# A change to a kernel

A Trainium2 kernel in Tile. Each change is traced through the code before it is run; then its result is given, and at the end why.

## The inputs

From the reference program:

~~~python
D_MODEL = 1024
BATCH = 1
SEQ = 512
DEPTH = 2
SB_HEADS = 4
SB_HEAD_DIM = 128
SB_WIDTH = SB_HEADS * SB_HEAD_DIM
SB_BLOCK = 128
SSM_D_INNER = 3 * D_MODEL // 2
SSM_HEAD_DIM = 64
SSM_HEADS = SSM_D_INNER // SSM_HEAD_DIM
SSM_GROUPS = 8
SSM_STATE = 128
SSM_CONV = 4
SSM_CHUNK = 128
SSM_CONV_DIM = SSM_D_INNER + 2 * SSM_GROUPS * SSM_STATE
FFN_HIDDEN = 2816
NORM_EPS = 1e-6
DT_MIN = 1e-3
DT_MAX = 1e-1
IN_WIDTH = 3 * SB_WIDTH + SSM_D_INNER + SSM_CONV_DIM + SSM_HEADS + 2 * D_MODEL
IN_SPLITS = (
    SB_WIDTH,
    2 * SB_WIDTH,
    3 * SB_WIDTH,
    3 * SB_WIDTH + SSM_D_INNER,
    3 * SB_WIDTH + SSM_D_INNER + SSM_CONV_DIM,
    3 * SB_WIDTH + SSM_D_INNER + SSM_CONV_DIM + SSM_HEADS,
    3 * SB_WIDTH + SSM_D_INNER + SSM_CONV_DIM + SSM_HEADS + D_MODEL,
)
kernel_name = "hybrid_stickbreaking_mamba2_macaron"
_drawn_inputs = setup_inputs
def setup_inputs(seed: int = 0) -> dict:
    key = jax.random.key(seed)
    ks = jax.random.split(key, 24)
    def dense(k, shape, fan_in):
        return jax.random.normal(k, shape, jnp.float32) * (fan_in ** -0.5)
    def gain(k, width):
        return 1.0 + 0.02 * jax.random.normal(k, (DEPTH, width), jnp.float32)
    dt = jnp.exp(jax.random.uniform(ks[8], (DEPTH, SSM_HEADS), jnp.float32,
                                    minval=math.log(DT_MIN), maxval=math.log(DT_MAX)))
    dt_bias = dt + jnp.log(-jnp.expm1(-dt))
    a_log = jnp.log(jax.random.uniform(ks[9], (DEPTH, SSM_HEADS), jnp.float32, minval=1.0, maxval=16.0))
    return {
        "x": jax.random.normal(ks[0], (BATCH, SEQ, D_MODEL), jnp.float32),
        "ffn1_norm": gain(ks[1], D_MODEL),
        "ffn1_w_up": dense(ks[2], (DEPTH, D_MODEL, 2 * FFN_HIDDEN), D_MODEL),
        "ffn1_w_down": dense(ks[3], (DEPTH, FFN_HIDDEN, D_MODEL), FFN_HIDDEN),
        "mix_norm": gain(ks[4], D_MODEL),
        "w_in": dense(ks[5], (DEPTH, D_MODEL, IN_WIDTH), D_MODEL),
        "conv_w": dense(ks[6], (DEPTH, SSM_CONV, SSM_CONV_DIM), SSM_CONV),
        "conv_b": 0.02 * jax.random.normal(ks[7], (DEPTH, SSM_CONV_DIM), jnp.float32),
        "dt_bias": dt_bias,
        "a_log": a_log,
        "d_skip": 1.0 + 0.02 * jax.random.normal(ks[10], (DEPTH, SSM_HEADS), jnp.float32),
        "ssm_norm": gain(ks[11], SSM_D_INNER),
        "w_branch_sb": dense(ks[12], (DEPTH, SB_WIDTH, D_MODEL), SB_WIDTH),
        "w_branch_ssm": dense(ks[13], (DEPTH, SSM_D_INNER, D_MODEL), SSM_D_INNER),
        "w_out": dense(ks[14], (DEPTH, D_MODEL, D_MODEL), D_MODEL),
        "ffn2_norm": gain(ks[15], D_MODEL),
        "ffn2_w_up": dense(ks[16], (DEPTH, D_MODEL, 2 * FFN_HIDDEN), D_MODEL),
        "ffn2_w_down": dense(ks[17], (DEPTH, FFN_HIDDEN, D_MODEL), FFN_HIDDEN),
        "final_norm": 1.0 + 0.02 * jax.random.normal(ks[18], (D_MODEL,), jnp.float32),
    }
def setup_inputs(seed=0):
    import zlib
    import numpy as np
    out = dict(_drawn_inputs(seed))
    spreads = {}
    factors = {'ffn1_norm': 4.034,
     'conv_b': 2.958,
     'd_skip': 7.104,
     'ssm_norm': 4.299,
     'ffn2_norm': 5.583,
     'final_norm': 2.906}
    for name, (base, spread) in spreads.items():
        noise = np.random.default_rng([zlib.crc32(name.encode()), seed]).standard_normal(out[name].shape)
        drawn = base * np.exp(spread * noise) if base else spread * noise
        out[name] = __import__('jax').numpy.asarray(drawn.astype(out[name].dtype))
    for name, factor in factors.items():
        out[name] = (out[name] * factor).astype(out[name].dtype)
    return out
~~~

## The kernel

This version passes the check below. Parts that the changes do not touch are left out, as marked.

~~~python
from contextlib import ExitStack
import concourse.bass as bass
import concourse.tile as tile
from concourse import mybir
from concourse.masks import make_identity
F32 = mybir.dt.float32
F32R = mybir.dt.float32r
I32 = mybir.dt.int32
AF = mybir.ActivationFunctionType
ALU = mybir.AluOpType
PSUM = bass.MemoryType.PSUM
DRAM = bass.MemoryType.DRAM
ENGINES = {mybir.EngineType.PE, mybir.EngineType.Activation, mybir.EngineType.DVE, mybir.EngineType.Pool}
P = 128
SEQ = 512
NT = SEQ // P
DM = 1024
KB = DM // P
DEPTH = 2
SBH = 4
SBW = SBH * P
DIN = 1536
GROUPS = 8
HPG = 3
HD = 64
GW = HPG * HD
HEADS = GROUPS * HPG
FFN = 2816
FB = FFN // P
SLICES = ((0, 8), (8, 16), (16, 22))
EPS = 1e-6
KCONV = 4
OFF_Q, OFF_K, OFF_V = 0, SBW, 2 * SBW
OFF_Z = 3 * SBW
OFF_X = OFF_Z + DIN
OFF_B = OFF_X + DIN
OFF_C = OFF_B + GROUPS * P
OFF_DT = OFF_C + GROUPS * P
OFF_GS = OFF_DT + HEADS
OFF_GM = OFF_GS + DM
G_FFN1, G_MIX, G_FFN2, G_FIN = 0, 8, 16, 24
G_SSM = 32
G_DTB = 44
G_ALOG = G_DTB + 1
G_D = G_ALOG + 1
NPAR = G_D + HEADS
GROUP_ORDER = (3, 4, 0, 1, 2)
EARLY = 6
GATE_AT = {1: "gs", 3: "gm"}
MERGE_ORDER = tuple(range(EARLY, KB)) + tuple(range(EARLY))
NCONV = GROUPS * 4 * (KCONV + 1)
def group_cols(g):
    x0, z0 = OFF_X + g * GW, OFF_Z + g * GW
    b0, c0 = OFF_B + g * P, OFF_C + g * P
    return (list(range(x0, x0 + GW)) + list(range(z0, z0 + GW))
            + list(range(b0, b0 + P)) + list(range(c0, c0 + P)))
def ssm_rows():
    rows = []
    for p in range(GROUPS // 2):
        a, b = 2 * p * GW, (2 * p + 1) * GW
        rows += list(range(a, a + P)) + list(range(b, b + P))
        rows += list(range(a + P, a + GW)) + list(range(b + P, b + GW))
    return rows
def qkv_order():
    yield from (("q", 0), ("k", 0), ("q", 1), ("k", 1), ("v", 0), ("v", 1))
    for h in range(2, SBH):
        yield from (("q", h), ("k", h), ("v", h))
        if h == SBH - 2:
            yield "dt", None
def unit_order(layer):
    def ffn(f):
        for s, (j0, j1) in enumerate(SLICES):
            for j in range(j0, j1):
                yield (layer, f, "gate", j), KB
                yield (layer, f, "up", j), KB
            for m in range(KB):
                yield (layer, f, "down", s, m), j1 - j0
    yield from ffn(1)
    for t, h in qkv_order():
        yield ((layer, "dt") if t == "dt" else (layer, t, h)), KB
    for g in range(GROUPS):
        for i, c in enumerate(GROUP_ORDER):
            yield (layer, "grp", g, c), KB
            if g < EARLY and i in GATE_AT:
                yield (layer, GATE_AT[i], g), KB
    for m in range(EARLY, KB):
        yield (layer, "gs", m), KB
        yield (layer, "gm", m), KB
    for m in MERGE_ORDER[:2]:
        yield (layer, "bsb", m), SBH
    for i, m in enumerate(MERGE_ORDER):
        yield (layer, "bssm", m, 0), 6
        yield (layer, "bssm", m, 1), 6
        if i + 2 < KB:
            yield (layer, "bsb", MERGE_ORDER[i + 2]), SBH
    for m in range(KB):
        yield (layer, "out", m), KB
    yield from ffn(2)
def all_units():
    table, off = {}, 0
    for layer in range(DEPTH):
        for key, n in unit_order(layer):
            table[key] = (off, n)
            off += n * P * P
    return table, off
class Builder:
    LOOK = 2
    AHEAD = 4
    PITCH = 5
    ROOM = 3
    SPARE = 2
    def __init__(self, ctx, tc, xT, wflat, par, taps, out):
        self.tc, self.nc = tc, tc.nc
        self.ctx = ctx
        self.xT, self.wflat, self.par, self.taps, self.out = xT, wflat, par, taps, out
        self.units, _ = all_units()
        self.keys = list(self.units)
        self.pos = 0
        self.raw, self.loaded = [], []
        self.count = 0
        self.side = []
        self.xd = None
    def name(self, s):
        self.count += 1
        return f"{s}_{self.count}"
    def t(self, pool, shape, tag, dtype=F32, bufs=None):
        return pool.tile(list(shape), dtype, tag=tag, name=self.name(tag), bufs=bufs)
    def spawn(self, gen, wait=0):
        self.side.append([gen, wait])
    def tick(self):
        for task in list(self.side):
            task[1] -= 1
            if task[1] <= 0:
                try:
                    task[1] = next(task[0])
                except StopIteration:
                    self.side.remove(task)
    def flush(self):
        while self.side:
            self.tick()
    def take(self, tag):
        while not self.room[tag]:
            yield 1
        self.room[tag] -= 1
        return self.t(self.mp, [P, SEQ], tag, bufs=self.ROOM)
    def give(self, *tags):
        for tag in tags:
            self.room[tag] += 1
    def fetch(self, i):
        off, n = self.units[self.keys[i]]
        raw = self.t(self.wraw, [P, KB * P], "wraw")
        self.nc.sync.dma_start(raw[:, :n * P], self.wflat[off:off + n * P * P].rearrange("(p f) -> p f", p=P))
        self.raw.append(raw)
    def convert(self, i):
        nc = self.nc
        key = self.keys[i]
        n = self.units[key][1] * P
        raw, self.raw[i] = self.raw[i], None
        hi = self.t(self.wsp, [P, KB * P], "whi", F32R)
        lo = self.t(self.wsp, [P, KB * P], "wlo", F32R)
        nc.scalar.copy(hi[:, :n], raw[:, :n])
        yield 2
        nc.vector.tensor_tensor(lo[:, :n], raw[:, :n], hi[:, :n].bitcast(F32), op=ALU.subtract)
        self.loaded[i] = (hi, lo)
    def ahead(self):
        last = len(self.keys) - 1
        while len(self.loaded) <= min(self.pos + self.LOOK, last):
            i = len(self.loaded)
            while len(self.raw) <= i:
                self.fetch(len(self.raw))
            self.loaded.append(None)
            self.spawn(self.convert(i))
        while len(self.raw) <= min(self.pos + self.AHEAD, last) and len(self.raw) - len(self.loaded) < 2:
            self.fetch(len(self.raw))
    def unit(self, *key):
        assert self.keys[self.pos] == key, (self.keys[self.pos], key)
        self.ahead()
        w = self.loaded[self.pos]
        assert w is not None, key
        self.loaded[self.pos] = None
        self.pos += 1
        return w
    def mm3(self, ps, a, b, start, stop, **kw):
        mm = self.nc.tensor.matmul
        mm(ps, a[0], b[0], start=start, stop=False, **kw)
        mm(ps, a[1], b[0], start=False, stop=False, **kw)
        mm(ps, a[0], b[1], start=False, stop=stop, **kw)
    def dense(self, ps, w, rhs, k0, k1, start=True, stop=True, each=None):
        for k in range(k0, k1):
            ks = slice((k - k0) * P, (k - k0 + 1) * P)
            self.mm3(ps, (w[0][:, ks], w[1][:, ks]), rhs[k], start and k == k0, stop and k == k1 - 1)
            if each is not None:
                next(each, None)
            self.tick()
    def product(self, rhs, *key):
        ps = self.t(self.pmm, [P, SEQ], "mm")
        self.dense(ps, self.unit(*key), rhs, 0, self.units[key][1])
        return ps
    def project(self, *key, swap=False, aside=False):
        ps = self.t(self.pa, [P, SEQ], "pa") if aside else self.t(self.pmm, [P, SEQ], "mm")
        w, normed = self.unit(*key), self.normed
        if swap and not normed and self.scaled_blocks >= KB // 2:
            new = []
            each = self.swapped(new)
            for _ in range(len(self.hx)):
                next(each)
            self.dense(ps, w, self.h, 0, KB, each=each)
            self.h, self.normed = new, True
        else:
            self.dense(ps, w, self.h, 0, KB)
        return ps, normed
    def swapped(self, new):
        nc = self.nc
        for k in range(KB):
            hi, lo = self.hx[k] if k < len(self.hx) else self.pair(self.hp, ("hhi", "hlo"))
            new.append((hi, lo))
            nc.scalar.copy(hi, self.tt[k])
            nc.vector.tensor_tensor(lo, self.tt[k], hi.bitcast(F32), op=ALU.subtract)
            yield
    def scale_blocks(self, gain):
        while self.rs is None:
            yield 1
        for k in range(KB):
            self.nc.vector.scalar_tensor_tensor(self.tt[k], self.x[k], gain[:, k:k + 1], self.rs,
                                                op0=ALU.mult, op1=ALU.mult)
            self.scaled_blocks = k + 1
            yield 1
    def open_norm(self, tiles, gain):
        self.tt, self.normed, self.scaled_blocks = tiles, False, 0
        self.spawn(self.scale_blocks(gain))
    def split(self, parts, src, scale=None):
        hi, lo = parts
        if scale is None:
            self.nc.scalar.copy(hi, src)
        else:
            self.nc.scalar.activation(hi, src, AF.Copy, scale=scale)
        yield 1
        if scale is None:
            self.nc.vector.tensor_tensor(lo, src, hi.bitcast(F32), op=ALU.subtract)
        else:
            self.nc.vector.scalar_tensor_tensor(lo, src, scale, hi.bitcast(F32), op0=ALU.mult, op1=ALU.subtract)
    def pair(self, pool, tags, shape=(P, SEQ)):
        return tuple(self.t(pool, shape, tag, F32R) for tag in tags)
    def opening_loads(self):
        nc, n = self.nc, KB * P // 2
        self.raw = [self.t(self.wraw, [P, KB * P], "wraw") for _ in range(2)]
        for half in range(2):
            hs = slice(half * n, half * n + n)
            for i, raw in enumerate(self.raw):
                off, _ = self.units[self.keys[i]]
                src = self.wflat[off:off + KB * P * P].rearrange("(p f) -> p f", p=P)
                nc.scalar.dma_start(raw[:, hs], src[:, hs])
        for m in range(KB):
            nc.sync.dma_start(self.x[m], self.xT[m])
    def opening(self, gain):
        nc, n = self.nc, 2 * P
        raws, w = self.raw, []
        self.raw, self.loaded = [None, None], [None, None]
        for _ in raws:
            w.append((self.t(self.wsp, [P, KB * P], "whi", F32R), self.t(self.wsp, [P, KB * P], "wlo", F32R)))
        ps = [self.t(self.pmm, [P, SEQ], "mm") for _ in raws]
        for k in range(KB):
            for i, (raw, (hi, lo)) in enumerate(zip(raws, w)):
                if k % 2 == 0:
                    cs = slice(k * P, k * P + n)
                    nc.scalar.copy(hi[:, cs], raw[:, cs])
                    nc.vector.tensor_tensor(lo[:, cs], raw[:, cs], hi[:, cs].bitcast(F32), op=ALU.subtract)
                if i == 0:
                    for _ in self.norm_split(k, gain):
                        pass
            ks, h = slice(k * P, k * P + P), self.h[k]
            for a, b in ((0, 0), (1, 0), (0, 1)):
                for p, parts in zip(ps, w):
                    nc.tensor.matmul(p, parts[a][:, ks], h[b], start=k + a + b == 0, stop=k == KB - 1 and b == 1)
            if k >= KB - 3 and k % 2:
                self.pos = k // 2 - 2
                self.ahead()
            self.tick()
            self.tick()
        self.pos = 2
        return ps
    def consts(self):
        nc = self.nc
        c = self.cst
        self.ident = c.tile([P, P], F32, name="ident")
        make_identity(nc, self.ident)
        self.ones = c.tile([P, P], F32, name="ones")
        nc.vector.memset(self.ones, 1.0)
        self.eps = c.tile([P, 1], F32, name="eps")
        nc.vector.memset(self.eps, EPS)
        self.nones = c.tile([P, P], F32R, name="nones")
        self.ntri = c.tile([P, P], F32R, name="ntri")
        with self.tc.tile_pool(name="cst_tmp", bufs=1, reuse_waits="tile") as tp:
            neg = tp.tile([P, P], F32, name="neg")
            nc.vector.memset(neg, -1.0)
            nc.vector.tensor_copy(self.nones, neg)
            tri = tp.tile([P, P], F32, name="tri")
# ... lines 298 to 300 left out
    def rsqrt_small(self, v, y):
        eng = self.nc.vector
        t = self.t(self.mp, v.shape, "gnt", bufs=1)
        eng.tensor_scalar(y.bitcast(I32), v.bitcast(I32), -0.5, 1597463007.0, op0=ALU.mult, op1=ALU.add)
        for _ in range(3):
            eng.scalar_tensor_tensor(t, y, -0.5, v, op0=ALU.mult, op1=ALU.mult)
            eng.tensor_tensor(t, t, y, op=ALU.mult)
            eng.scalar_tensor_tensor(y, t, 1.5, y, op0=ALU.add, op1=ALU.mult)
    def norm_start(self):
        self.h = []
        self.rs = None
    def norm_split(self, m, gain):
        nc, x = self.nc, self.x[m]
        hi, lo = self.pair(self.hp, ("hhi", "hlo"))
        nc.scalar.activation(hi, x, AF.Copy, scale=gain[:, m:m + 1])
        yield 1
        nc.vector.scalar_tensor_tensor(lo, x, gain[:, m:m + 1], hi.bitcast(F32), op0=ALU.mult, op1=ALU.subtract)
        self.h.append((hi, lo))
    def norm_square(self, m, last=False):
        nc, x = self.nc, self.x[m]
        if m == 0:
            self.acc = self.t(self.nrm, [P, SEQ], "acc")
            nc.scalar.activation(self.acc, x, AF.Square)
            return
        sq = self.t(self.nrm, [P, SEQ], "sq")
        nc.scalar.activation(sq, x, AF.Square)
        self.parts = [self.acc]
        if last and m == KB - 1:
            self.parts.append(sq)
            return
        yield 1
        eng = nc.gpsimd if self.pos > 2 and m < KB - 1 else nc.vector
        eng.tensor_tensor(self.acc, self.acc, sq, op=ALU.add)
    def norm_end(self, wait):
        nc = self.nc
        yield wait
        ps = self.t(self.ptr, [P, SEQ], "pt")
        for part in self.parts:
            nc.tensor.matmul(ps, self.ones, part, start=part is self.parts[0], stop=part is self.parts[-1])
        yield 3
        y, t = self.t(self.nrm, [P, SEQ], "rs"), self.t(self.nrm, [P, SEQ], "acc")
        v = self.t(self.nrm, [P, SEQ], "sq")
        nc.scalar.activation(y, ps, AF.Ln, scale=1.0 / DM, bias=self.eps)
        nc.scalar.activation(y, y, AF.Exp, scale=-0.5)
        nc.vector.tensor_scalar(v, ps, 1.0 / DM, EPS, op0=ALU.mult, op1=ALU.add)
        yield 2
        nc.vector.tensor_tensor(t, y, v, op=ALU.mult)
        nc.vector.scalar_tensor_tensor(t, t, -0.5, y, op0=ALU.mult, op1=ALU.mult)
        nc.vector.scalar_tensor_tensor(y, t, 1.5, y, op0=ALU.add, op1=ALU.mult)
        self.rs = y
    def scaled(self, r, ps, scale=None):
        nc = self.nc
        while self.rs is None:
            yield 1
        if scale is None:
            nc.vector.tensor_tensor(r, ps, self.rs, op=ALU.mult)
        else:
            nc.vector.scalar_tensor_tensor(r, ps, scale, self.rs, op0=ALU.mult, op1=ALU.mult)
    def gate(self, pg, g, normed):
        nc = self.nc
        if normed:
            nc.scalar.activation(g, pg, AF.Silu)
        else:
            yield from self.scaled(g, pg)
            yield 3
            nc.scalar.activation(g, g, AF.Silu)
            yield 1
            nc.gpsimd.tensor_tensor(g, g, self.rs, op=ALU.mult)
        self.gated[g.name] = True
        yield 1
    def up(self, pu, g, fp, ap, act):
        while not self.gated.pop(g.name, False):
            yield 1
        a = self.t(fp, [P, SEQ], "a")
        self.nc.vector.tensor_tensor(a, pu, g, op=ALU.mult)
        yield 1
        parts = self.pair(ap, ("act", "act"))
        yield from self.split(parts, a)
        act.append(parts)
    def down(self, pd, m, gain, last):
        x = self.x[m]
        self.nc.vector.scalar_tensor_tensor(x, pd, 0.5, x, op0=ALU.mult, op1=ALU.add)
        if last:
            yield from self.x_final(m, gain)
    def x_final(self, m, gain):
        x = self.x[m]
        yield 1
        if gain is not None:
            yield from self.norm_split(m, gain)
        else:
            self.xg.append(self.t(self.fin, [P, SEQ], "xg", bufs=KB))
        if m == 0:
            self.nc.scalar.preload_act_table_set("natural_log_exp_and_others")
        yield from self.norm_square(m, gain is None)
        if gain is None:
            self.nc.scalar.activation(self.xg[m], x, AF.Copy, scale=self.pars[0][:, G_FIN + m:G_FIN + m + 1])
        if self.xd is not None:
            self.nc.sync.dma_start(self.xd[m], x)
        if m == KB - 1:
            yield from self.norm_end(3)
    def ffn(self, layer, f, gain, gain_next):
        tc = self.tc
        with tc.tile_pool(name=f"act{layer}{f}", bufs=18, reuse_waits="tile") as ap, \
                tc.tile_pool(name=f"ffn{layer}{f}", bufs=3, reuse_waits="tile") as fp, \
                tc.tile_pool(name=f"hx{layer}{f}", bufs=self.SPARE, reuse_waits="tile") as hx, \
                tc.tile_pool(name=f"tt{layer}{f}", bufs=KB, reuse_waits="tile") as tp:
            self.hx = [self.pair(hx, ("xhi", "xlo")) for _ in range(self.SPARE)]
            self.gated = {}
            self.open_norm([self.t(tp, [P, SEQ], "tt") for _ in range(KB)], gain)
            for s, (j0, j1) in enumerate(SLICES):
                act = []
                last = s == len(SLICES) - 1
                for j in range(j0, j1):
                    g = self.t(fp, [P, SEQ], "g")
                    if self.pos == 0:
                        (pg, pu), normed = self.opening(gain), False
                        self.spawn(self.gate(pg, g, normed))
                    else:
                        pg, normed = self.project(layer, f, "gate", j)
                        self.spawn(self.gate(pg, g, normed))
                        pu, _ = self.project(layer, f, "up", j, swap=True)
                    self.spawn(self.up(pu, g, fp, ap, act))
                for m in range(KB):
                    ps = self.t(self.pmm, [P, SEQ], "mm")
                    self.dense(ps, self.unit(layer, f, "down", s, m), act, 0, j1 - j0)
                    if last and m == 0:
                        self.norm_start()
                        self.xd = self.t(self.dr, [KB, P, SEQ], "xd") if f == 1 else None
                    self.spawn(self.down(ps, m, gain_next, last))
    def dt_stage(self, layer, ps):
        nc, mp = self.nc, self.mp
        par = self.pars[layer]
        b = [slice(32 * i, 32 * i + 32) for i in range(4)]
        x = yield from self.take("raw")
        nc.vector.tensor_scalar(x, ps, par[:, G_DTB:G_DTB + 1], None, op0=ALU.add)
        restart = self.t(mp, [P, NT, P], "y", bufs=1)
        nc.gpsimd.memset(restart, 1.0)
        nc.gpsimd.memset(restart[:, :, 0:1], 0.0)
        yield 2
        u = yield from self.take("raw")
        nc.scalar.activation(u, x, AF.Abs)
        nc.scalar.activation(u, u, AF.Exp, scale=-1.0)
        yield 2
        w = yield from self.take("cv")
        dt = yield from self.take("cv")
        nc.vector.tensor_scalar(w, u, 1.0, None, op0=ALU.add)
        yield 1
        nc.scalar.activation(dt, w, AF.Ln)
        na = self.t(mp, [P, 1], "na", bufs=1)
        nc.scalar.activation(na, par[:, G_ALOG:G_ALOG + 1], AF.Exp)
        yield 1
        nc.vector.tensor_scalar(w, w, -1.0, None, op0=ALU.add)
        nc.vector.tensor_tensor(u, u, w, op=ALU.subtract)
        yield 1
        nc.vector.tensor_tensor(dt, dt, u, op=ALU.add)
        nc.vector.scalar_tensor_tensor(dt, x, 0.0, dt, op0=ALU.max, op1=ALU.add)
        nc.vector.tensor_scalar(na, na, -1.0, None, op0=ALU.mult)
# ... lines 458 to 488 left out
    def transposed(self, src, n=NT):
        pt = self.t(self.ptr, [P, SEQ], "pt")
        for c in range(n):
            cs = slice(c * P, (c + 1) * P)
            self.nc.tensor.transpose(pt[:, cs], src[:, cs], self.ident)
        return pt[:, :n * P].rearrange("p (c d) -> p c d", d=P)
    def qkv_parts(self, t, ps, normed, parts):
        scale = P ** -0.5 if t == "q" else None
        if normed and t != "v":
# ... lines 498 to 515 left out
        parts[t] = two
    def causal(self, ap, op):
        self.nc.gpsimd.affine_select(out=ap, in_=ap, pattern=[[1, P]], compare_op=op, fill=0.0,
                                     base=0, channel_multiplier=-1)
    def attention(self, h, parts):
        nc, mp = self.nc, self.mp
        while self.attention_on or "k" not in parts:
# ... lines 523 to 528 left out
        pzs, sps, ws, bufs, ready = {}, {}, {}, {}, set()
# ... lines 530 to 575 left out
        while 3 not in ws:
# ... lines 577 to 579 left out
        while 2 not in ws:
# ... lines 581 to 583 left out
        while 0 not in sps:
# ... lines 585 to 596 left out
        two = self.pair(self.yo, ("ohi", "olo"))
# ... lines 598 to 603 left out
        early = len(self.y_sb) < SBH or not self.dt_done
# ... lines 605 to 647 left out
    def load_cum(self, g):
        self.cumb = self.t(self.mp, [P, HPG, SEQ], "cumb", bufs=1)
        self.nc.sync.dma_start(self.cumb, self.cum_d[g * HPG:(g + 1) * HPG, :].partition_broadcast(P))
    def ssd_group(self, layer, g, proj):
# ... lines 652 to 663 left out
        finished = []
        def heads(ap):
            return ap.rearrange("p (h d) -> p h d", d=HD)
        def wide(ap):
            return ap.unsqueeze(2).to_broadcast([P, HPG, HD])
        def col(band, c):
            return tok[:, c, 32 * band + h0:32 * band + h0 + HPG]
        def span(c):
            return slice(c * P, (c + 1) * P)
# ... lines 673 to 761 left out
        for src, blk in todo:
# ... lines 763 to 768 left out
            hi, lo = self.pair(self.yt, ("yt", "yt"))
            nc.scalar.activation(hi, pt, AF.Copy, scale=gain)
            yield 1
            nc.vector.scalar_tensor_tensor(lo, pt, gain, hi.bitcast(F32), op0=ALU.mult, op1=ALU.subtract)
            self.y_ssm[blk] = (hi, lo)
        self.groups_left -= 1
    def sigma(self, ps, r, spill=None):
        yield 1
        self.nc.scalar.activation(r, ps, AF.Tanh, scale=0.5)
        if spill is None:
            self.gated[r.name] = True
        else:
            yield 2
            self.nc.sync.dma_start(spill, r)
    def gated_part(self, ps, r):
        while r.name not in self.gated:
            yield 1
        self.nc.vector.scalar_tensor_tensor(r, r, 1.0, ps, op0=ALU.add, op1=ALU.mult)
    def merge(self, ps, gs, gm, mg):
        yield from self.gated_part(ps, gm)
        self.nc.vector.tensor_tensor(gs, gs, gm, op=ALU.add)
        yield 1
        two = self.pair(mg, ("mhi", "mlo"))
        yield from self.split(two, gs)
        self.merged.append(two)
    def mix_out(self, ps, m, gain):
        x = self.x[m]
        self.nc.vector.scalar_tensor_tensor(x, ps, 0.5, x, op0=ALU.mult, op1=ALU.add)
        yield from self.x_final(m, gain)
    def mixer(self, layer):
        nc, tc = self.nc, self.tc
        self.y_sb, self.y_ssm = [], [None] * (DIN // P)
        gain = self.pars[layer][:, G_MIX:G_MIX + KB]
        self.open_norm(self.x, gain)
        self.hx = []
        first = []
        order = list(qkv_order())
        for i in range(4):
            while i == 3 and self.scaled_blocks < KB // 2:
                self.tick()
            first.append(self.project(layer, *order[i], swap=i == 3, aside=i < 2))
        xd, self.xd = self.xd, None
        self.xpool.__exit__(None, None, None)
        with ExitStack() as mix:
            enter = mix.enter_context
            self.yo = enter(tc.tile_pool(name=f"yo{layer}", bufs=SBH, reuse_waits="tile"))
            self.yt = enter(tc.tile_pool(name=f"yt{layer}", bufs=24, reuse_waits="tile"))
            gp = enter(tc.tile_pool(name=f"gates{layer}", bufs=2, reuse_waits="tile"))
            gates, self.gated = {}, {}
            self.gd = self.t(self.dr, [2 * EARLY, P, SEQ], "gd")
            def open_gate(t, m):
                ps, _ = self.project(layer, t, m)
                r = self.t(gp, [P, SEQ], t)
                self.spawn(self.sigma(ps, r, self.gd[2 * m + (t == "gm")] if m < EARLY else None))
                return r
            def branch_sb(m):
                self.spawn(self.gated_part(self.product(self.y_sb, layer, "bsb", m), gates[m][0]))
            with tc.tile_pool(name=f"mp{layer}", bufs=2, reuse_waits="tile") as self.mp:
                self.attention_on, self.ssd_on, self.dt_done = False, False, False
                self.groups_left, self.cumb = GROUPS, None
                self.room = {"raw": self.ROOM, "cv": self.ROOM}
                self.scratch, self.scratch_free = self.t(self.mp, [P, HPG, SEQ], "cumb", bufs=1), list(range(HPG))
                parts = [{} for _ in range(SBH)]
                for i, (t, h) in enumerate(order):
                    if t == "dt":
                        self.spawn(self.dt_stage(layer, self.project(layer, "dt")[0]))
                        continue
                    ps, normed = first[i] if i < len(first) else self.project(layer, t, h)
                    self.spawn(self.qkv_parts(t, ps, normed, parts[h]))
                    if t == "k":
# ... lines 839 to 855 left out
            with tc.tile_pool(name=f"mg{layer}", bufs=KB, reuse_waits="tile") as mg, \
                    tc.tile_pool(name=f"gr{layer}", bufs=2, reuse_waits="tile") as gr:
                self.merged = []
                def refill(i):
                    m = MERGE_ORDER[i]
                    gates[m] = [self.t((gp, gr)[i // 2 % 2], [P, SEQ], t) for t in ("gs", "gm")]
                    for r, src in zip(gates[m], self.gd[2 * m:2 * m + 2]):
                        nc.sync.dma_start(r, src)
                        self.gated[r.name] = True
                def merge(i, ps):
                    yield from self.merge(ps, *gates.pop(MERGE_ORDER[i]), mg)
                    if i + 4 < KB:
                        refill(i + 4)
# ... lines 869 to 885 left out
    def open_x(self):
        self.xpool = self.tc.tile_pool(name=self.name("xpool"), bufs=KB, side="right", reuse_waits="tile")
        xp = self.xpool.__enter__()
        self.x = [self.t(xp, [P, SEQ], "x") for _ in range(KB)]
    def build(self):
        nc, tc, enter = self.nc, self.tc, self.ctx.enter_context
        self.cst = enter(tc.tile_pool(name="cst", bufs=1))
        self.nrm = enter(tc.tile_pool(name="nrm", bufs=1))
        self.hp = enter(tc.tile_pool(name="hp", bufs=KB))
        self.wraw = enter(tc.tile_pool(name="wraw", bufs=3))
        self.wsp = enter(tc.tile_pool(name="wsp", bufs=3))
        self.dr = enter(tc.tile_pool(name="dr", bufs=2, space=DRAM))
        self.pmm = enter(tc.tile_pool(name="pmm", bufs=4, space=PSUM))
        self.pa = enter(tc.tile_pool(name="pa", bufs=2, space=PSUM))
        self.ptr = enter(tc.tile_pool(name="ptr", bufs=2, space=PSUM))
        self.open_x()
        nc.scalar.preload_act_table_set("natural_log_exp_and_others")
        self.pars = [self.cst.tile([P, NPAR], F32, name=f"par{layer}") for layer in range(DEPTH)]
        nc.scalar.dma_start(self.pars[0], self.par[0])
        self.opening_loads()
        nc.scalar.dma_start(self.pars[1], self.par[1])
        self.consts()
        warm = self.t(self.ptr, [P, SEQ], "pt")
        for _ in range(8):
            nc.tensor.matmul(warm[:, :P], self.ones, self.ones, start=True, stop=True)
        self.norm_start()
        for m in range(KB):
            self.spawn(self.norm_square(m), 12 + m)
        self.spawn(self.norm_end(22))
        for layer in range(DEPTH):
            par = self.pars[layer]
            self.ffn(layer, 1, par[:, G_FFN1:G_FFN1 + KB], par[:, G_MIX:G_MIX + KB])
            self.mixer(layer)
            if layer < DEPTH - 1:
                self.ffn(layer, 2, par[:, G_FFN2:G_FFN2 + KB], self.pars[layer + 1][:, G_FFN1:G_FFN1 + KB])
        with tc.tile_pool(name="fin", bufs=KB, reuse_waits="tile") as self.fin:
            self.xg = []
            self.ffn(DEPTH - 1, 2, self.pars[DEPTH - 1][:, G_FFN2:G_FFN2 + KB], None)
            self.flush()
            for m in range(KB):
                nc.vector.tensor_tensor(self.xg[m], self.xg[m], self.rs, op=ALU.mult)
                nc.sync.dma_start(self.out[m], self.xg[m])
        self.xpool.__exit__(None, None, None)
def decoder(tc, xT, wflat, par, taps, out):
    with ExitStack() as ctx:
        with tc.manual_schedule(engines=ENGINES):
            Builder(ctx, tc, xT, wflat, par, taps, out).build()
def lay_out(inputs):
    import numpy as np
    a = {k: np.asarray(v) for k, v in inputs.items()}
    table, total = all_units()
    flat = np.empty(total, np.float32)
    rows = ssm_rows()
    for layer in range(DEPTH):
        w_in = a["w_in"][layer]
        w_ssm = a["w_branch_ssm"][layer][rows]
        dt_w = np.zeros((DM, 4, 32), np.float32)
        dt_w[:, :, :HEADS] = w_in[:, None, OFF_DT:OFF_DT + HEADS]
        grp = [w_in[:, group_cols(g)] for g in range(GROUPS)]
        for key, n in unit_order(layer):
            kind = key[1] if key[1] not in (1, 2) else key[2]
            if kind in ("gate", "up"):
                w = a[f"ffn{key[1]}_w_up"][layer]
                c0 = key[3] * P + (FFN if kind == "up" else 0)
                blk = w[:, c0:c0 + P]
            elif kind == "down":
                j0, j1 = SLICES[key[3]]
                blk = a[f"ffn{key[1]}_w_down"][layer][j0 * P:j1 * P, key[4] * P:(key[4] + 1) * P]
            elif kind == "dt":
                blk = dt_w.reshape(DM, P)
            elif kind in ("q", "k", "v"):
                c0 = {"q": OFF_Q, "k": OFF_K, "v": OFF_V}[kind] + key[2] * P
                blk = w_in[:, c0:c0 + P]
            elif kind == "grp":
                blk = grp[key[2]][:, key[3] * P:(key[3] + 1) * P]
            elif kind in ("gs", "gm"):
                c0 = (OFF_GS if kind == "gs" else OFF_GM) + key[2] * P
                blk = w_in[:, c0:c0 + P]
            elif kind == "bsb":
                blk = a["w_branch_sb"][layer][:, key[2] * P:(key[2] + 1) * P]
            elif kind == "bssm":
                r0 = key[3] * 6 * P
                blk = w_ssm[r0:r0 + 6 * P, key[2] * P:(key[2] + 1) * P]
            else:
                rows_out = [k * P + r for k in MERGE_ORDER for r in range(P)]
                blk = a["w_out"][layer][rows_out, key[2] * P:(key[2] + 1) * P]
            off, _ = table[key]
            dst = flat[off:off + n * P * P].reshape(P, n, P)
            dst[...] = blk.reshape(n, P, P).transpose(1, 0, 2)
    par = np.zeros((DEPTH, P, NPAR), np.float32)
    taps = np.zeros((DEPTH, P, NCONV), np.float32)
    for layer in range(DEPTH):
        p = par[layer]
        p[:, G_FFN1:G_FFN1 + KB] = a["ffn1_norm"][layer].reshape(KB, P).T
# ... lines 980 to 1001 left out
def kernel(**inputs):
# ... lines 1003 to 1009 left out
    for name, a in lay_out(inputs).items():
        a = _np.ascontiguousarray(a)
        arrays[f"in_{name}_dram"] = a
        args.append(nc.dram_tensor(f"in_{name}_dram", a.shape, _mybir.dt.from_np(a.dtype), kind="ExternalInput").ap())
    out = nc.dram_tensor("out_0_dram", (KB, P, SEQ), _mybir.dt.float32, kind="ExternalOutput").ap()
# ... lines 1015 to 1020 left out
~~~

## The check

Each version is built for the chip and then run in the instruction-level simulator with its race detector on. The run must end, and the outputs must be finite and agree with the reference within bounds. A version can fail by a data race, a semaphore race, a deadlock, NaN or inf, wrong values, a read of memory that it has not written, or a refusal by the build. The simulator fills memory that was never written with NaN and refuses most reads of bytes that still belong to an earlier tile. Tile gives a tile its slot at its first write; tiles of one tag take their slots in the order in which the code first writes them, while other ready work may be reordered; a deadlock over slots is found when the kernel is built.

## Change 1, to the kernel above

~~~diff
--- before.py
+++ after.py
@@ -27,7 +27,9 @@
 HEADS = GROUPS * HPG
 FFN = 2816
 FB = FFN // P
-SLICES = ((0, 8), (8, 16), (16, 22))
+SLICES = ((0, 6), (6, 12), (12, 18), (18, 22))
+SEVEN = ("11", "12", "s2", "s1", "s3", "s4", "22")
+STORED = ("11", "12", "s1", "22")
 EPS = 1e-6
 KCONV = 4
 OFF_Q, OFF_K, OFF_V = 0, SBW, 2 * SBW
@@ -67,12 +69,18 @@
         yield from (("q", h), ("k", h), ("v", h))
         if h == SBH - 2:
             yield "dt", None
+def pairs_from(layer, f):
+    return 6 if (layer, f) == (0, 1) else 4
 def unit_order(layer):
     def ffn(f):
         for s, (j0, j1) in enumerate(SLICES):
             for j in range(j0, j1):
-                yield (layer, f, "gate", j), KB
-                yield (layer, f, "up", j), KB
+                if j < pairs_from(layer, f):
+                    yield (layer, f, "gate", j), KB
+                    yield (layer, f, "up", j), KB
+                elif j % 2 == 0:
+                    for part in SEVEN:
+                        yield (layer, f, "pair", j, part), KB
             for m in range(KB):
                 yield (layer, f, "down", s, m), j1 - j0
     yield from ffn(1)
@@ -101,7 +109,8 @@
     for layer in range(DEPTH):
         for key, n in unit_order(layer):
             table[key] = (off, n)
-            off += n * P * P
+            if "pair" not in key or key[-1] in STORED:
+                off += n * P * P
     return table, off
 class Builder:
     LOOK = 2
@@ -120,6 +129,10 @@
         self.count = 0
         self.side = []
         self.xd = None
+        self.sums, self.early = {}, {}
+        for i, key in enumerate(self.keys):
+            if "pair" in key and key[-1] in ("s1", "s3"):
+                self.early.setdefault(i - (5 if key[-1] == "s1" else 4), []).append(key)
     def name(self, s):
         self.count += 1
         return f"{s}_{self.count}"
@@ -146,16 +159,41 @@
     def give(self, *tags):
         for tag in tags:
             self.room[tag] += 1
+    def stored(self, key):
+        off, n = self.units[key]
+        return self.wflat[off:off + n * P * P].rearrange("(p f) -> p f", p=P)
     def fetch(self, i):
-        off, n = self.units[self.keys[i]]
-        raw = self.t(self.wraw, [P, KB * P], "wraw")
-        self.nc.sync.dma_start(raw[:, :n * P], self.wflat[off:off + n * P * P].rearrange("(p f) -> p f", p=P))
+        key = self.keys[i]
+        raw = None
+        if "pair" not in key or key[-1] in ("11", "12", "22"):
+            raw = self.t(self.wraw, [P, KB * P], "wraw")
+            self.nc.sync.dma_start(raw[:, :self.units[key][1] * P], self.stored(key))
+            if key[-1] in ("11", "12"):
+                self.sums[key] = raw
         self.raw.append(raw)
+        for key in self.early.get(i, ()):
+            base = key[:-1]
+            raw = self.sums[key] = self.t(self.sx, [P, KB * P], key[-1], bufs=2)
+            self.nc.sync.dma_start(raw, self.stored(base + ("s1",)))
+            self.nc.gpsimd.dma_start(raw, self.stored(base + ("22" if key[-1] == "s1" else "11",)), accum_op=ALU.add)
     def convert(self, i):
         nc = self.nc
         key = self.keys[i]
         n = self.units[key][1] * P
         raw, self.raw[i] = self.raw[i], None
+        if key[-1] in ("s1", "s3"):
+            raw = self.sums[key] if key[-1] == "s1" else self.sums.pop(key)
+        elif key[-1] in ("s2", "s4"):
+            base = key[:-1]
+            if key[-1] == "s2":
+                raw = self.sums[key] = self.t(self.sx, [P, KB * P], "s2", bufs=1)
+                a, b = self.sums[base + ("s1",)], self.sums.pop(base + ("11",))
+            else:
+                raw = a = self.sums.pop(base + ("s2",))
+                b = self.sums.pop(base + ("12",))
+                self.sums.pop(base + ("s1",))
+            nc.vector.tensor_tensor(raw, a, b, op=ALU.add)
+            yield 1
         hi = self.t(self.wsp, [P, KB * P], "whi", F32R)
         lo = self.t(self.wsp, [P, KB * P], "wlo", F32R)
         nc.scalar.copy(hi[:, :n], raw[:, :n])
@@ -206,6 +244,8 @@
                 next(each)
             self.dense(ps, w, self.h, 0, KB, each=each)
             self.h, self.normed = new, True
+            if self.th is not None:
+                self.spawn(self.combine())
         else:
             self.dense(ps, w, self.h, 0, KB)
         return ps, normed
@@ -225,6 +265,25 @@
                                                 op0=ALU.mult, op1=ALU.mult)
             self.scaled_blocks = k + 1
             yield 1
+    def combine(self):
+        nc, half = self.nc, SEQ // 2
+        a, b = slice(0, half), slice(half, SEQ)
+        for k in range(KB // 2):
+            u, v = self.tt[k], self.tt[k + KB // 2]
+            nc.vector.tensor_tensor(u[:, a], u[:, a], u[:, b], op=ALU.subtract)
+            nc.vector.tensor_tensor(u[:, b], v[:, b], u[:, b], op=ALU.subtract)
+            yield 1
+            nc.vector.scalar_tensor_tensor(v[:, b], u[:, a], -1.0, v[:, b], op0=ALU.mult, op1=ALU.subtract)
+            nc.vector.scalar_tensor_tensor(v[:, a], v[:, b], -1.0, v[:, a], op0=ALU.mult, op1=ALU.subtract)
+            yield 1
+            for i in (k, k + KB // 2):
+                hi = self.th[i]
+                nc.scalar.copy(hi, self.tt[i])
+                yield 1
+                lo = self.t(self.tp, [P, SEQ], "tt", F32R)
+                nc.vector.tensor_tensor(lo, self.tt[i], hi.bitcast(F32), op=ALU.subtract)
+                self.diff[i] = (hi, lo)
+            self.combined = k + 1
     def open_norm(self, tiles, gain):
         self.tt, self.normed, self.scaled_blocks = tiles, False, 0
         self.spawn(self.scale_blocks(gain))
@@ -368,15 +427,60 @@
             nc.gpsimd.tensor_tensor(g, g, self.rs, op=ALU.mult)
         self.gated[g.name] = True
         yield 1
-    def up(self, pu, g, fp, ap, act):
+    def up(self, pu, g, fp, parts):
         while not self.gated.pop(g.name, False):
             yield 1
         a = self.t(fp, [P, SEQ], "a")
         self.nc.vector.tensor_tensor(a, pu, g, op=ALU.mult)
         yield 1
-        parts = self.pair(ap, ("act", "act"))
         yield from self.split(parts, a)
-        act.append(parts)
+    def pair_of_blocks(self, base, fp, two):
+        nc, half, n = self.nc, SEQ // 2, KB // 2
+        assert self.normed and self.combined == n
+        a, b = slice(0, half), slice(half, SEQ)
+        lower, upper = self.h[:n], self.h[n:]
+        diff = self.diff
+        chain, ps2 = (self.t(self.pmm, [P, SEQ], "mm") for _ in range(2))
+        ps3 = self.t(self.pa, [P, SEQ], "pa")
+        def product(ps, part, rhs, cols, start):
+            hi, lo = self.unit(*base, part)
+            for j in range(2):
+                for k in range(n):
+                    ks = slice((j * n + k) * P, (j * n + k + 1) * P)
+                    self.mm3(ps[:, j * half:(j + 1) * half], (hi[:, ks], lo[:, ks]),
+                             [r[:, cols] for r in rhs[k]], start and k == 0, k == n - 1, skip_group_check=True)
+                    if k % 2:
+                        self.tick()
+        def activate(g, c, cols):
+            nc.scalar.activation(g, g, AF.Silu)
+            while c is None or not c:
+                yield 1
+            yield 1
+            r = self.t(fp, [P, SEQ], "a")
+            nc.vector.scalar_tensor_tensor(r, c[0], -1.0, g, op0=ALU.mult, op1=ALU.mult)
+            yield 1
+            r = r.rearrange("p (j t) -> p j t", j=2)
+            yield from self.split([t.rearrange("p (j t) -> p j t", j=2)[:, :, cols] for t in two], r)
+        up1, up2 = [], []
+        g1, g2 = (self.t(fp, [P, SEQ], "g") for _ in range(2))
+        product(chain, "11", lower, a, True)
+        nc.scalar.copy(g1, chain)
+        product(ps2, "12", upper, a, True)
+        nc.vector.tensor_tensor(g1, g1, ps2, op=ALU.add)
+        self.spawn(activate(g1, up1, a))
+        product(chain, "s2", diff[n:], b, False)
+        nc.scalar.copy(g2, chain)
+        product(ps3, "s1", diff[:n], a, True)
+        c = self.t(fp, [P, SEQ], "c", bufs=2)
+        nc.scalar.copy(c, ps3)
+        product(chain, "s3", diff[:n], b, False)
+        nc.vector.tensor_tensor(c, chain, c, op=ALU.add)
+        up2.append(c)
+        product(ps3, "s4", upper, b, False)
+        nc.vector.tensor_tensor(g2, g2, ps3, op=ALU.add)
+        self.spawn(activate(g2, up2, b))
+        product(chain, "22", diff[n:], a, False)
+        up1.append(chain)
     def down(self, pd, m, gain, last):
         x = self.x[m]
         self.nc.vector.scalar_tensor_tensor(x, pd, 0.5, x, op0=ALU.mult, op1=ALU.add)
@@ -388,7 +492,7 @@
         if gain is not None:
             yield from self.norm_split(m, gain)
         else:
-            self.xg.append(self.t(self.fin, [P, SEQ], "xg", bufs=KB))
+            self.xg.append(self.t(self.hp, [P, SEQ], "hhi", F32R).bitcast(F32))
         if m == 0:
             self.nc.scalar.preload_act_table_set("natural_log_exp_and_others")
         yield from self.norm_square(m, gain is None)
@@ -400,17 +504,30 @@
             yield from self.norm_end(3)
     def ffn(self, layer, f, gain, gain_next):
         tc = self.tc
-        with tc.tile_pool(name=f"act{layer}{f}", bufs=18, reuse_waits="tile") as ap, \
+        with tc.tile_pool(name=f"act{layer}{f}", bufs=8, reuse_waits="tile") as ap, \
                 tc.tile_pool(name=f"ffn{layer}{f}", bufs=3, reuse_waits="tile") as fp, \
                 tc.tile_pool(name=f"hx{layer}{f}", bufs=self.SPARE, reuse_waits="tile") as hx, \
-                tc.tile_pool(name=f"tt{layer}{f}", bufs=KB, reuse_waits="tile") as tp:
+                tc.tile_pool(name=f"sx{layer}{f}", bufs=2, reuse_waits="tile") as self.sx, \
+                tc.tile_pool(name=f"tt{layer}{f}", bufs=KB + 2, reuse_waits="tile") as tp:
             self.hx = [self.pair(hx, ("xhi", "xlo")) for _ in range(self.SPARE)]
             self.gated = {}
-            self.open_norm([self.t(tp, [P, SEQ], "tt") for _ in range(KB)], gain)
+            self.th = [self.t(tp, [P, SEQ], "th", F32R, bufs=KB) for _ in range(KB)]
+            tiles = [None] * KB
+            for k in range(KB // 2):
+                tiles[k], tiles[k + KB // 2] = (self.t(tp, [P, SEQ], "tt") for _ in range(2))
+            self.tp, self.diff = tp, [None] * KB
+            self.open_norm(tiles, gain)
             for s, (j0, j1) in enumerate(SLICES):
                 act = []
                 last = s == len(SLICES) - 1
                 for j in range(j0, j1):
+                    if j % 2 == 0:
+                        two = self.pair(ap, ("act", "act"), (P, 2 * SEQ))
+                        act += [tuple(t[:, i * SEQ:(i + 1) * SEQ] for t in two) for i in range(2)]
+                    if j >= pairs_from(layer, f):
+                        if j % 2 == 0:
+                            self.pair_of_blocks((layer, f, "pair", j), fp, two)
+                        continue
                     g = self.t(fp, [P, SEQ], "g")
                     if self.pos == 0:
                         (pg, pu), normed = self.opening(gain), False
@@ -419,7 +536,7 @@
                         pg, normed = self.project(layer, f, "gate", j)
                         self.spawn(self.gate(pg, g, normed))
                         pu, _ = self.project(layer, f, "up", j, swap=True)
-                    self.spawn(self.up(pu, g, fp, ap, act))
+                    self.spawn(self.up(pu, g, fp, act[-2 + j % 2]))
                 for m in range(KB):
                     ps = self.t(self.pmm, [P, SEQ], "mm")
                     self.dense(ps, self.unit(layer, f, "down", s, m), act, 0, j1 - j0)
@@ -800,7 +917,7 @@
         self.y_sb, self.y_ssm = [], [None] * (DIN // P)
         gain = self.pars[layer][:, G_MIX:G_MIX + KB]
         self.open_norm(self.x, gain)
-        self.hx = []
+        self.hx, self.th = [], None
         first = []
         order = list(qkv_order())
         for i in range(4):
@@ -918,13 +1035,12 @@
             self.mixer(layer)
             if layer < DEPTH - 1:
                 self.ffn(layer, 2, par[:, G_FFN2:G_FFN2 + KB], self.pars[layer + 1][:, G_FFN1:G_FFN1 + KB])
-        with tc.tile_pool(name="fin", bufs=KB, reuse_waits="tile") as self.fin:
-            self.xg = []
-            self.ffn(DEPTH - 1, 2, self.pars[DEPTH - 1][:, G_FFN2:G_FFN2 + KB], None)
-            self.flush()
-            for m in range(KB):
-                nc.vector.tensor_tensor(self.xg[m], self.xg[m], self.rs, op=ALU.mult)
-                nc.sync.dma_start(self.out[m], self.xg[m])
+        self.xg = []
+        self.ffn(DEPTH - 1, 2, self.pars[DEPTH - 1][:, G_FFN2:G_FFN2 + KB], None)
+        self.flush()
+        for m in range(KB):
+            nc.vector.tensor_tensor(self.xg[m], self.xg[m], self.rs, op=ALU.mult)
+            nc.sync.dma_start(self.out[m], self.xg[m])
         self.xpool.__exit__(None, None, None)
 def decoder(tc, xT, wflat, par, taps, out):
     with ExitStack() as ctx:
@@ -944,7 +1060,14 @@
         grp = [w_in[:, group_cols(g)] for g in range(GROUPS)]
         for key, n in unit_order(layer):
             kind = key[1] if key[1] not in (1, 2) else key[2]
-            if kind in ("gate", "up"):
+            if kind == "pair":
+                if key[-1] not in STORED:
+                    continue
+                r0, c0 = {"11": (0, 0), "12": (DM // 2, 0), "s1": (0, FFN), "22": (DM // 2, FFN)}[key[-1]]
+                c0 += key[3] * P
+                w = a[f"ffn{key[1]}_w_up"][layer][r0:r0 + DM // 2]
+                blk = np.concatenate([w[:, c0:c0 + P], w[:, c0 + P:c0 + 2 * P]])
+            elif kind in ("gate", "up"):
                 w = a[f"ffn{key[1]}_w_up"][layer]
                 c0 = key[3] * P + (FFN if kind == "up" else 0)
                 blk = w[:, c0:c0 + P]
~~~

### Trace

1. Hunks in order.
- `SLICES` becomes four slices, 6+6+6+4 blocks. `SEVEN` and `STORED` name the parts of a pair.
- `unit_order`: from `pairs_from` on (6 for layer 0 ffn 1, else 4), each pair of blocks becomes seven units. `all_units` stores four of them.
- `__init__`, `stored`, `fetch`, `convert`: `sums`, `early`, DMAs with `accum_op` into the new tags s1 and s3 (2 slots each), and s2 (1 slot).
- `project` spawns `combine`, which rewrites `tt` and makes `diff` from tags `th` and `tt`.
- `up` takes its `parts`. `pair_of_blocks` is new: tags "mm", "pa", "g", "a", "c".
- `x_final`: xg comes from `hp` tag "hhi".
- `ffn`: `act` has 8 tiles of [P, 1024], `tt` has 10 slots, `th` has 8. `mixer` sets `th` to None. The `fin` pool goes. `lay_out` packs the pairs.

2. Algebra. Write gate = A11·B1 + A12·B2 and up = A21·B1 + A22·B2, tokens halved as a and b. Stored "s1" holds A21 and the DMA adds "22", so s1 = A21+A22. s3 = A21+A11, s2 = s1+A11, s4 = s2+A12. `combine` gives u[a] = B11−B12, u[b] = B22−B12, v[b] = (B12−B11)−B22, v[a] = −v[b]−B21. This is Winograd's form with A21 and A22 negated, so the up results come out negated, and `-1.0` in `activate` corrects that. The sums g1 = P1+P2, g2 = U2+P5+P3, c = U3+P5 and chain = U3 + A22·T4 all match. The formulas are sound.

3. Layout. `blk` is two stacked [512, 128] pieces, so dst block j*4+k matches `(j * n + k) * P`. Key (layer, f, "pair", j, part) gives kind "pair". Parts that are not stored are skipped, and their offsets are not advanced. Consistent.

4. Weight fetch. Positions in a pair: 11=0, 12=1, s2=2, s1=3, s3=4, s4=5, 22=6. s1 is loaded at fetch −2 and s3 at fetch 0. In an ffn with `pairs_from` 4 the pair starts at base+8, so s1 comes at fetch base+6; before the ffn, fetches reach at most base+3, so `self.sx` is open. wraw has 3 slots: 11, 12 and 22 fill them. 11' (index 7) comes at pos 3, after the s2 add emitted at pos 0; 12' (index 8) comes at pos 4, after the s4 add emitted in pos 3's ticks. The accumulating DMA is on the gpsimd queue, where the Trainium skill puts accumulation, and its tile was written by the sync DMA, an overlap Tile orders. `convert` of s2 needs four ticks, while two units ahead give eight. No `assert w is not None` trips.

5. Is `combine` finished by the first pair? In an ffn after the mixer, rs is set about 12 ticks after the last block; the j=1 up comes after 24 ticks, so the swap happens there. `combine` needs 17 runs, and j=2 and 3 give 32 ticks. The assertion holds.

6. tt slots: 8 tiles and then 8 `lo` tiles in 10 slots. First writes go tt0..tt7 (`scale_blocks`), then lo0 and lo4 into the two spare slots. lo1 and lo5 can use what tt0 and tt4 freed. Allocation from a free pool closes it. Under a strict rotation in first-write order lo2 would want tt2's slot while reading tt2; the printed code does not settle which rule holds, so a small deadlock risk stays.

7. Space per partition in the ffn, KiB: nrm 6, hp 32, wraw 12, wsp 24, x 16, act 32, fp 6+6+4 = 16, hx 8, sx 20, tt 20, th 16. The sum is 202 KiB = 206848 bytes. Against about 208 KiB (about 212,800), about 6,000 are left for cst. Visible there: pars 560, four [P,P] tiles 2048, eps 4. Two tap tiles of 640 would add 1280. About 3.9 KB fits, though part of cst is left out.

8. PSUM bits. `product` runs j=0 and then j=1 in one bank, each with `start and k == 0`. For "11": j=0 columns 0-255 start and finish, then j=1 starts on columns 256-511. The Trainium skill says a first_mm clears the written bits over the whole 2 KiB bank in the quadrants written. So the j=1 start clears the bits of columns 0-255. Next "s2" runs with start False: in columns 0-255 the bits are clear and its first matmul overwrites P1. The same happens in ps3: "s4" overwrites P5 for block j. `skip_group_check=True` only silences a check. So g2, c and chain are wrong for the first block of every pair: finite wrong values, on every schedule.

9. Are the act tiles written before `down` reads them? Formerly `act.append(parts)` came after the split, so a missing block could not be read. Now `act += [...]` lists the tiles before any write. `up1.append(chain)` comes after the last tick of product "22", and the loop goes straight to the down product; `unit` and `ahead` do not tick.

In `dense`, block k is read and then one tick runs. `activate(g1, up1, a)` is waiting in `while c is None or not c`. Tick 1 leaves the loop and meets the bare `yield 1`. Tick 2 writes r. Tick 3 emits the hi copy. Tick 4 emits lo.

Slices of six: the last pair is k=4 and 5. Reading k=4 follows four ticks, so lo is just emitted. That closes for s=1 and 2 (and for s=0 where it ends in a pair).

Last slice (18, 22): `dense(ps, ..., act, 0, 4)`. The last pair, j=20, is k=2 and 3. Reading k=2 follows two ticks: only r exists. hi's columns a are emitted at tick 3 and lo's at tick 4, after the matmuls that read act[2]. Even k=3 comes after hi but before lo.

10. Do the b columns help? `activate(g2, up2, b)` was spawned before "22", whose four ticks emit silu, r, hi and lo. So b is written and the tile holds a slot, but columns 0-255 of act[2] have no earlier writer. Tile takes dependencies in the order of the code, so the matmul is not made to wait for the later copy; that copy becomes a write after the read. The slot was used by earlier act tiles (the pair of j=20 is the eleventh pair, 22 tiles through 8 slots), so the bytes belong to an earlier tile. This is met in layer 0, ffn 1, s=3, m=0.

11. Remaining places. xg in "hhi": eight tiles, after the last pair's matmuls have read h. `activate` has at most one PSUM input (chain), with g in SBUF. The rearranged 3-D split is 2×256 on both sides. mm slots: 4, with chain and ps2 two per pair. None of these fails.

12. Weighing. Two faults are certain: the cleared bits (step 8), seen only when outputs are compared, and the early read in the last slice (step 9), which the simulator refuses as it runs in the first ffn. The early read is met first. A slot deadlock at build is a minor possibility. The forecast is a read of bytes not yet written for that tile.

Verdict before the run: it reads memory that it has not written, or goes out of bounds (chance of passing: 4 in 100).

### Result

The version read memory that it had not written, or went out of bounds.

~~~text
RuntimeError: Attempt to read data for sbuf tensor act_458_3031 (id: 412) accessed memory that's potentially conflicting with
  - act_307_1886 (line 140, 
~~~

## Trying a fix

Step 9 found it: `act_458_3031` is pair j=20's hi tile and `act_307_1886` pair j=12's, eight tiles back. The text is cut after line 140. The down loop must await both `activate` splits. Step 8's cleared PSUM bits are mended too: one start per bank.

~~~diff
--- before.py
+++ after.py
@@ -131,4 +131,5 @@
         self.xd = None
         self.sums, self.early = {}, {}
+        self.splitting = 0
         for i, key in enumerate(self.keys):
             if "pair" in key and key[-1] in ("s1", "s3"):
@@ -449,5 +450,5 @@
                     ks = slice((j * n + k) * P, (j * n + k + 1) * P)
                     self.mm3(ps[:, j * half:(j + 1) * half], (hi[:, ks], lo[:, ks]),
-                             [r[:, cols] for r in rhs[k]], start and k == 0, k == n - 1, skip_group_check=True)
+                             [r[:, cols] for r in rhs[k]], start and j == 0 and k == 0, k == n - 1, skip_group_check=True)
                     if k % 2:
                         self.tick()
@@ -462,5 +463,7 @@
             r = r.rearrange("p (j t) -> p j t", j=2)
             yield from self.split([t.rearrange("p (j t) -> p j t", j=2)[:, :, cols] for t in two], r)
+            self.splitting -= 1
         up1, up2 = [], []
+        self.splitting += 2
         g1, g2 = (self.t(fp, [P, SEQ], "g") for _ in range(2))
         product(chain, "11", lower, a, True)
@@ -538,4 +541,6 @@
                         pu, _ = self.project(layer, f, "up", j, swap=True)
                     self.spawn(self.up(pu, g, fp, act[-2 + j % 2]))
+                while self.splitting:
+                    self.tick()
                 for m in range(KB):
                     ps = self.t(self.pmm, [P, SEQ], "mm")
~~~

The counter reaches zero only when hi and lo of both halves are emitted, so every down matmul follows its writers. The loop ends, because `up1` and `up2` are filled by then. The four added ticks only bring spawned work forward and add no tile. With one start per bank, block j=1 finds its bits clear and overwrites, while later parts add to both blocks. What remains is the accuracy of the seven-product form and accesses the first fault hid. Chance of passing: 80 in 100.

The patched version passed the check.

The run confirms that the patched version passes, though not on a chip; neither of the two mends ran alone. The patch cures both faults and keeps the whole change. It ticks before `down` in each slice that ends in a pair, though only (18, 22) needs it. The forecast's "every down matmul follows its writers" is too wide: `splitting` counts only the halves of pairs, while blocks 4 and 5 of the first slice of layer 0 ffn 1, which go through `up`, still rest on `dense`'s ticks.

## Why change 1 failed

Tile takes dependencies in the order of the code, so a later write cannot feed an earlier read. In the original kernel `act.append(parts)` stood after the split, so no tile was listed before its writers. A chip would multiply an older pair's values (not run), so harm is real. For PSUM the rule is the Trainium skill's: a first_mm clears the written bits over the whole bank in the quadrants written.

The trace in hindsight. The forecast was right. Step 9 decided it, with step 10 explaining why the bytes belong to an earlier tile; the recount agrees. Step 6's doubt about a slot deadlock and step 7's about space, which rested partly on the left-out part of `consts`, are settled, since the program was built and ran. Step 8's second fault could not show in the failing run, which stopped before any comparison. It rests on that rule, and the patched version, which has one start per bank, agrees with the reference within bounds.

To carry over. When a change lists tiles for a consumer before deferred tasks write them, count the ticks from the last enabling event to the final emitted write, and compare with the ticks before that tile's first read, in the slice that reaches it soonest.
